# A change to a kernel

A Trainium2 kernel in raw Bass. Each change is traced through the code before it is run; then its result is given, and at the end why.

## The inputs

From the reference program:

~~~python
D_MODEL = 1024
BATCH = 1
SEQ = 256
DEPTH = 2
N_MIXERS = 2
N_POOL_LAYERS = (DEPTH + 1) // 2
N_MLA_LAYERS = DEPTH // 2
POOL_WINDOWS = (2, 4, 8, 16)
N_POOL_GROUPS = len(POOL_WINDOWS)
POOL_GROUP = D_MODEL // N_POOL_GROUPS
N_HEADS = D_MODEL // 128
QK_NOPE_DIM = 128
QK_ROPE_DIM = 64
V_HEAD_DIM = 128
Q_LORA_RANK = 3 * D_MODEL // 8
KV_LORA_RANK = D_MODEL // 8
QK_HEAD_DIM = QK_NOPE_DIM + QK_ROPE_DIM
ROPE_THETA = 10000.0
Q_BLOCK = 128
D_FF = ((8 * D_MODEL // 3 + 255) // 256) * 256
RMS_EPS = 1e-6
DEPTH_2 = 1
MEM_LEN = 256
NSA_HEADS = 8
NSA_KV_HEADS = 2
NSA_HEAD_DIM = 64
NSA_REP = NSA_HEADS // NSA_KV_HEADS
CMP_BLOCK = 32
CMP_STRIDE = 16
SEL_BLOCK = 64
N_SELECT = 16
WINDOW = 512
NSA_WIDTH = NSA_HEADS * NSA_HEAD_DIM
KV_WIDTH = NSA_KV_HEADS * NSA_HEAD_DIM
GMLP_WIDTH = 256
GMLP_GROUPS = 4
GMLP_CHUNK = 128
CONV_WIDTH = 256
CONV_TAPS = 31
MIX_WIDTH = NSA_WIDTH + GMLP_WIDTH + CONV_WIDTH
IN_WIDTH = sum(IN_SPLITS)
XATTN_HEADS = 4
D_FF_2 = 2816
def setup_inputs(seed=0):
    out = dict(first_inputs(seed))
    for name, value in second_inputs(seed + 1).items():
        if name != "x":
            out[name + "_2"] = value
    return out
def setup_inputs(seed=0):
    import zlib
    import numpy as np
    out = dict(_drawn_inputs(seed))
    spreads = {}
    factors = {'norm_mix': 2.823,
     'norm_ffn': 2.699,
     'pool_scale': 2.942,
     'mla_q_norm': 8.0,
     'mla_kv_norm': 8.0,
     'mix_norm_g_2': 3.068,
     'gmlp_ln_g_2': 8.0,
     'gmlp_ln_b_2': 8.0,
     'gmlp_bs_2': 8.0,
     'conv_dw_b_2': 3.306,
     'conv_ln_g_2': 5.937,
     'conv_ln_b_2': 7.751,
     'mix_out_g_2': 3.68,
     'xattn_norm_g_2': 8.0,
     'mem_norm_g_2': 8.0,
     'ffn_norm_g_2': 4.936,
     'ffn_dw_b_2': 5.005,
     'final_norm_g_2': 2.894}
    for name, (base, spread) in spreads.items():
        noise = np.random.default_rng([zlib.crc32(name.encode()), seed]).standard_normal(out[name].shape)
        drawn = base * np.exp(spread * noise) if base else spread * noise
        out[name] = __import__('jax').numpy.asarray(drawn.astype(out[name].dtype))
    for name, factor in factors.items():
        out[name] = (out[name] * factor).astype(out[name].dtype)
    return out
~~~

## The kernel

This version passes the check below. Parts that the changes do not touch are left out, as marked.

~~~python
from contextlib import ExitStack
import numpy as np
import concourse.bass as bass
from concourse import mybir
F32 = mybir.dt.float32
F32R = mybir.dt.float32r
I32 = mybir.dt.int32
ACT = mybir.ActivationFunctionType
ALU = mybir.AluOpType
AX = mybir.AxisListType
P = 128
SEQ = 256
NT = SEQ // P
D = 1024
KD = D // P
HALF = 512
EPS = 1e-6
ROOT_D = 2.0 ** -5
assert D * ROOT_D ** 2 == 1.0
# ... lines 20 to 22 left out
NG = len(POOL_WINDOWS)
EDGE = max(POOL_WINDOWS)
# ... lines 25 to 27 left out
QLR = 384
# ... lines 29 to 39 left out
NSA_SCALE = float(DH) ** -0.5
CMP_BLOCK = 32
CMP_STRIDE = 16
NCMP = (SEQ - CMP_BLOCK) // CMP_STRIDE + 1
CMP_KT = CMP_BLOCK * DH // P
GW = 256
GG = 4
CW_ = 256
TAPS = 31
PAD = TAPS - 1
# ... lines 50 to 56 stand in the diff
KEY_BLOCKS = ((0, 2), (2, 2), (4, 1), (5, 1), (6, 2))
NKB = len(KEY_BLOCKS)
XSCALE = float(XHD) ** -0.5
GELU_C = 0.044715
GELU_S = float(np.sqrt(2.0 / np.pi))
WOUT_ORDER = (2, 3, 0, 1)
VECTOR_TAPS = [(k, c) for k in range(TAPS) for c in range(2)]
BATCHES = ((0, 0, 0, 4), (0, 1, 0, 4), (1, 0, 0, 2), (1, 0, 2, 2), (1, 1, 0, 2), (1, 1, 2, 2))
HEADS_DONE = [sum(GROUPS * x[3] for x in BATCHES[:b]) for b in range(len(BATCHES) + 1)]
C_MIX0, C_MIX1, C_FFN = 0, 8, 16
C_QN, C_KVN = 32, 35
# ... lines 68 to 86 left out
def constants():
# ... lines 88 to 104 left out
    for g, win in enumerate(POOL_WINDOWS):
# ... lines 106 to 113 left out
def weight_blocks(w):
# ... lines 115 to 130 left out
    def rowpair(name, src, i):
        halves(name, rows(src)[:, 2 * i:2 * i + 2, :], 2, D)
# ... lines 133 to 148 left out
    for b, a in enumerate((HEADS * NOPE, 0, HEADS // 2 * NOPE)):
        halves(f"uq{b}", rows(w["mla_w_uq"][0])[:, :, a:a + HALF], 3, HALF)
    mem(2)
    halves("ukv", w["mla_w_ukv"][0].rearrange("p (k c) -> p k c", k=2), 2, D)
# ... lines 153 to 186 left out
def build(nc, w, consts, bands, columns_in, positions_in, out):
    blocks = weight_blocks(w)
    names = [b[0] for b in blocks]
    at = {name: names.index(name) for name in names}
# ... lines 191 to 201 left out
    with ExitStack() as ctx:
        def sb(name, shape, dt=F32):
            return ctx.enter_context(nc.sbuf_tensor(name, shape, dt))
        def sem(name):
            return ctx.enter_context(nc.semaphore(name))
# ... lines 207 to 209 left out
        xt = sb("x_tok", [P, NT, D])
        xhl = sb("xhl", [P, 2, KD, SEQ], F32R)
        xh, xl = xhl[:, 0, :, :], xhl[:, 1, :, :]
        mh = sb("mh", [P, KD, SEQ], F32R)
        ml = sb("ml", [P, KD, SEQ], F32R)
        km = sb("k_mem", [P, KD, SEQ])
        vm = sb("v_mem", [P, NT, D])
# ... lines 217 to 223 left out
        gain = sb("gain", [P, D])
        junk = sb("junk", [P, HALF])
        ss = sb("ss", [P, 16, NT, 2])
        st1 = sb("st1", [P, 16, NT])
        st2 = sb("st2", [P, 16, NT])
        rstd = sb("rstd", [P, 16, NT])
        mhalf = sb("mhalf", [P, 16])
# ... lines 231 to 253 left out
        pscale = at_("pscale", [1, D])
        draw = [at_(f"draw{s}", [P, D], off=(0 if s == 0 else None)) for s in range(3)]
        dh = [at_(f"dh{s}", [P, D], F32R) for s in range(3)]
        dl = [at_(f"dl{s}", [P, D], F32R) for s in range(3)]
# ... lines 258 to 266 left out
        XN = 9 * D * 4
        xn = at_("xn", [P, NT, D], off=XN)
# ... lines 269 to 297 left out
        vx = at_("vx", [P, VGL], off=XN + D * 4)
        vxh, vxl = at_("vxh", [P, VGL], F32R), at_("vxl", [P, VGL], F32R)
        yn = at_("yn", [P, NT, D], off=XN)
# ... lines 301 to 319 left out
        bank = [ctx.enter_context(nc.psum_tensor(f"bank{i}", [P, HALF], F32)) for i in range(8)]
        raw_full = [sem(f"raw_full{s}") for s in range(3)]
        hi_done, lo_done, block_used = sem("hi_done"), sem("lo_done"), sem("block_used")
# ... lines 323 to 329 left out
        first_lo = sem("first_lo")
        x_tile = [sem(f"x_tile{t}") for t in range(NT)]
        pool_part, pool_hi, pool_lo = [sem("pool_part0"), sem("pool_part1")], sem("pool_hi"), sem("pool_lo")
        con_loaded, band_loaded = sem("con_loaded"), sem("band_loaded")
        mem_loaded, pscale_loaded = sem("mem_loaded"), sem("pscale_loaded")
        col_loaded = sem("col_loaded")
        gain_loaded, pos_loaded = sem("gain_loaded"), sem("pos_loaded")
        last_gain_loaded = sem("last_gain_loaded")
# ... lines 338 to 346 stand in the diff
        scaled = sem("scaled")
        rope_a, rope_s = sem("rope_a"), sem("rope_s")
        ds_out, mla_sq, mla_rs, mla_scaled = sem("ds_out"), sem("mla_sq"), sem("mla_rs"), sem("mla_scaled")
        cq_t, cq_hi, cq_lo = sem("cq_t"), sem("cq_hi"), sem("cq_lo")
        kr_done, kr_t, kr_out = sem("kr_done"), sem("kr_t"), sem("kr_out")
        qk_mm, qk_out = sem("qk_mm"), sem("qk_out")
        v_mm, v_out, v2_out = sem("v_mm"), sem("v_out"), sem("v2_out")
        qr_done, qr_t, qr_out = sem("qr_done"), sem("qr_t"), sem("qr_out")
# ... lines 355 to 395 left out
        def _(sp):
# ... lines 397 to 403 left out
            def ffn(layer):
                n0, m0 = at[f"ffn{layer}"], STEPS * layer
# ... lines 406 to 423 left out
                if layer == 0:
                    sp.dma_start(memt[:, :, :], mem_dram).then_inc(mem_loaded, 16)
                    sp.dma_start(gain[:, :], w["norm_final"].rearrange("(a d) -> a d", a=1).to_broadcast([P, D])) \
# ... lines 427 to 437 left out
            for t in range(NT):
                sp.dma_start(xt[:, t, :], x_dram[:, t, :]).then_inc(x_tile[t], 16)
# ... lines 440 to 443 left out
            for i, (v, (ks, cs_), src) in enumerate(blocks[0][2]):
# ... lines 445 to 449 left out
            while n < NB:
# ... lines 451 to 453 left out
                else:
                    if n == at["z_kcvc"] + 6:
# ... lines 456 to 461 left out
                    if n == at["z_vsw"]:
                        sp.wait_ge(t_done, KD // 2 * 6)
                        z = NSA_HEADS * DH
                        last = slice((KD - 1) * P, D)
# ... lines 466 to 478 left out
        def _(act):
            junk_writer = [None]
            def junk_for(signal, count, width):
                if junk_writer[0] is not None:
                    act.wait_ge(*junk_writer[0])
                junk_writer[0] = (signal, count)
                return junk[:, 0:width]
            def hi(n):
# ... lines 487 to 489 left out
                if n >= 3:
                    act.wait_ge(block_used, n - 2)
# ... lines 492 to 494 left out
            def hi_half(n, half):
                if half == 0:
                    act.wait_ge(raw_full[n % 3], 32 * (n // 3 + 1))
                    act.wait_ge(block_used, n - 2)
                part = slice(half * D, (half + 1) * D)
                ins = act.activation(wh[n % 3][:, part], raw[n % 3][:, part], ACT.Copy)
                if half == 1:
                    ins.then_inc(hi_done, 1)
            def squares(q, src, ready, first):
                for t in range(NT):
                    for c in range(2):
                        if ready is not None:
                            act.wait_ge(ready, first + 2 * t + c)
                        act.activation(junk_for(sq_done, 4 * q + 2 * t + c + 1, HALF),
                                       src[:, t, c * HALF:(c + 1) * HALF], ACT.Square, scale=ROOT_D,
                                       accum_out=ss[:, q, t, c:c + 1]).then_inc(sq_done, 1)
            def normalise_first(q):
                act.wait_ge(rstd_done, NT * q + 1)
                for c in range(2):
                    cs_ = slice(c * HALF, (c + 1) * HALF)
                    act.activation(xn[:, 0, cs_], xt[:, 0, cs_], ACT.Copy, scale=rstd[:, q, 0:1]).then_inc(xn_act, 1)
# ... lines 516 to 522 left out
            def mem_block(i):
                n = at[f"mem{i}"]
                act.wait_ge(block_used, n + 1)
# ... lines 526 to 534 left out
            def ffn(layer, before):
# ... lines 536 to 540 left out
                def step(j, i, jj):
# ... lines 542 to 549 left out
                    if layer < 2:
                        act.activation(th[s][:, :], gs[:, :], ACT.Tanh, scale=0.5).then_inc(tanh_done, 1)
                    else:
                        last_tap(0, gs, cg[s])
                    act.wait_ge(block_used, n + 1)
# ... lines 555 to 563 left out
                    if layer == 2:
# ... lines 565 to 567 left out
                        act.activation(th[s][:, :], cg[s][:, :], ACT.Tanh, scale=0.5).then_inc(tanh_done, 1)
# ... lines 569 to 597 left out
            def square(q, n, src, t, c):
                act.activation(junk_for(sq_done, 4 * q + n + 1, HALF), src[:, t, c * HALF:(c + 1) * HALF], ACT.Square,
                               scale=ROOT_D, accum_out=ss[:, q, t, c:c + 1]).then_inc(sq_done, 1)
# ... lines 601 to 605 left out
            for half in range(2):
                split_t(0, xh, C_MIX0, 0, range(2 * half, 2 * half + 2), 2 * half)
                act.wait_ge(pool_scaled, 3 + half)
                part = slice(half * D, (half + 1) * D)
                act.activation(wh[0][:, part], raw[0][:, part], ACT.Copy).then_inc((pool_hi, hi_done)[half], 1)
            split_t(0, xh, C_MIX0, 0, range(4, 8), 4)
            hi(1)
            for n, (t, c) in enumerate(((0, 0), (1, 0), (0, 1), (1, 1))):
                act.wait_ge(res_done, n + 1)
# ... lines 615 to 625 left out
            act.wait_ge(block_used, at["down1"] + 1)
# ... lines 627 to 629 left out
            for t in range(NT):
                act.activation(junk_for(mla_sq, t + 1, QLR), ds[:, t, 0:QLR], ACT.Square,
                               accum_out=mst[:, 0, 0, t:t + 1]).then_inc(mla_sq, 1)
            after("down1")
            act.wait_ge(block_used, at["down2"] + 1)
# ... lines 635 to 637 left out
            for t in range(NT):
                act.activation(junk_for(mla_sq, t + 3, KVR), ds[:, t, QLR:QLR + KVR], ACT.Square,
                               accum_out=mst[:, 0, 1, t:t + 1]).then_inc(mla_sq, 1)
            after("down2")
            for f in range(4):
                act.wait_ge(cq_t, f // 2 + 1)
                act.activation(xh[:, f, :], bank[4 + f // 2][:, (f % 2) * SEQ:(f % 2 + 1) * SEQ], ACT.Copy,
                               scale=col[:, C_QN + f:C_QN + f + 1]).then_inc(cq_hi, 1)
            mem_block(1)
            after("mem1")
            def heads_out(dst, i):
                if i % 2:
                    act.wait_ge(block_used, at[f"uq{i // 2 + 1}"] + 1)
# ... lines 651 to 694 left out
            for h in range(HEADS):
# ... lines 696 to 699 left out
                if h == 0:
                    act.wait_ge(v_mm, 3)
                    act.activation(vv[:, 0, HALF:D], bank[VALUE_BANK[2]][:, :], ACT.Copy).then_inc(v2_out, 1)
# ... lines 703 to 716 left out
            squares(5, xt, res_done, 13)
            squares(6, xt, gained, 1)
# ... lines 719 to 727 left out
            act.wait_ge(block_used, at["z_gt"] + 1)
            act.activation(e1[:, :], bank[5][:, :], ACT.Tanh, scale=0.5).then_inc(z_out, 1)
            after("z_gt")
            for i in range(2):
                act.wait_ge(block_used, at[f"z_q{i}"] + 1)
# ... lines 733 to 739 left out
            act.wait_ge(block_used, at["z_ksw"] + 1)
# ... lines 741 to 746 left out
            def nsa_exp(b, g):
# ... lines 748 to 752 left out
                for j in range(n):
                    h = g * REP + j0 + j
                    act.activation(s2[g][:, j * keys:(j + 1) * keys], bank[g][:, j * keys:(j + 1) * keys], ACT.Exp,
                                   scale=NSA_SCALE, bias=nst[:, 1, t, br, h:h + 1],
                                   accum_out=nst[:, 2, t, br, h:h + 1]).then_inc(n_exp, 1)
# ... lines 758 to 762 left out
            def gelu_square(i):
                act.wait_ge(block_used, at[("z_v", "z_u")[i]] + 1)
                act.wait_ge(*((hc_done, 1) if i == 0 else (gz_d, 3)))
                act.activation(e1[:, :], bank[3][:, :], ACT.Square).then_inc(gz_a, 1)
            def gelu_tanh(i):
                act.wait_ge(gz_d, 3 * i + 2)
                act.activation(e1[:, :], e2[:, :], ACT.Tanh, scale=GELU_S).then_inc(gz_a, 1)
            nsa_exp(0, 0)
            act.wait_ge(block_used, at["z_vsw"] + 1)
# ... lines 772 to 775 left out
            for t in range(NT):
                act.activation(gate[:, t, :], bank[(7, 3)[t]][:, 2 * P:VGL], ACT.Tanh, scale=0.5).then_inc(gl_a, 1)
            after("z_vsw")
            act.wait_ge(block_used, at["z_kcvc"] + 1)
# ... lines 780 to 794 left out
            act.activation(hg[:, 0, :], hs, ACT.Square).then_inc(cmp_a, 1)
            act.wait_ge(cmp_d, 2)
            act.activation(hg[:, 1, :], hg[:, 2, :], ACT.Tanh, scale=GELU_S).then_inc(cmp_a, 1)
# ... lines 798 to 805 left out
            for g in range(GROUPS):
                rows_ = slice(g * DH, (g + 1) * DH)
                ins = act.activation(kcm[rows_, g, :], bank[2][rows_, 64:64 + NCMP], ACT.Copy, scale=0.5)
            ins.then_inc(cmp_out, 1)
            after("z_u")
            def y_squares(s, a, b):
                for t in range(NT):
                    act.activation(junk_for(y_sq, 2 * s + t - 1, b - a), yn[:, t, a:b], ACT.Square,
                                   accum_out=lst[:, 32 + 2 * s + t:33 + 2 * s + t]).then_inc(y_sq, 1)
# ... lines 815 to 819 left out
            act.activation(cm[1], cm[0], ACT.Exp, scale=NSA_SCALE).then_inc(cm_e, 1)
# ... lines 821 to 830 left out
            act.activation(e1[:, :], e2[:, :], ACT.Tanh, scale=0.5).then_inc(cv_a, 1)
# ... lines 832 to 838 left out
            for t in range(NT):
                act.wait_ge(y_nsa, t + 1)
                act.activation(junk_for(y_sq, 5 + t, HALF), yn[:, t, 0:HALF], ACT.Square,
                               accum_out=lst[:, 32 + t:33 + t]).then_inc(y_sq, 1)
# ... lines 843 to 847 left out
            squares(7, xt, res_done, 17)
            after(f"wout{WOUT_ORDER[3]}")
            def x_q(h):
                act.wait_ge(block_used, at[f"xq{h}"] + 1)
# ... lines 852 to 855 left out
            def x_exp(h):
                act.wait_ge(a_max, h + 1)
                for t in range(NT):
                    act.activation(sx[h % 2][:, t, :], bank[4 + h % 2][:, t * SEQ:(t + 1) * SEQ], ACT.Exp,
                                   scale=xsc[:, t:t + 1], bias=xst[:, h, 1, t:t + 1], accum_out=xst[:, h, 2, t:t + 1]) \
# ... lines 861 to 867 left out
            def x_o(h):
                act.wait_ge(ao_mm, h + 1)
                act.activation(mh[:, 2 * h:2 * h + 2, :].rearrange("p a s -> p (a s)"), bank[7][:, :], ACT.Copy) \
# ... lines 871 to 874 left out
            for h in range(1, XHEADS + 1):
                if h >= 2:
                    after(("xq2", "xq3", "xo0")[h - 2])
                if h + 1 < XHEADS:
                    x_q(h + 1)
                x_pt(h - 1)
                if h < XHEADS:
                    x_exp(h)
# ... lines 883 to 889 stand in the diff
            def last_square(t, c):
                act.wait_ge(res_done, 25 + 2 * t + c)
                act.activation(junk_for(sq_done, 4 * 9 + 2 * t + c + 1, HALF), xt[:, t, c * HALF:(c + 1) * HALF],
                               ACT.Square, scale=ROOT_D, accum_out=ss[:, 9, t, c:c + 1]).then_inc(sq_done, 1)
            def last_scale(t, c):
                cs_ = slice(c * HALF, (c + 1) * HALF)
                act.wait_ge(rstd_done, NT * 9 + t + 1)
                act.wait_ge(gained, 4 + 2 * t + c + 1)
                act.activation(xn[:, t, cs_], xn[:, t, cs_], ACT.Copy, scale=rstd[:, 9, t:t + 1]) \
# ... lines 899 to 906 left out
        def _(dve):
            order = [0]
            def then(ins):
                order[0] += 1
                ins.then_inc(dve_order, 1)
                dve.wait_ge(dve_order, order[0])
# ... lines 913 to 919 left out
            def split_t(e, hi_, lo_, c0, banks, ks=range(KD), done=0):
                for i, k in enumerate(ks):
# ... lines 922 to 927 left out
            def lo_half(n, half):
                part = slice(half * D, (half + 1) * D)
                dve.wait_ge(hi_done, n + 1)
                ins = dve.tensor_tensor(wl[n % 3][:, part], raw[n % 3][:, part], wh[n % 3][:, part].bitcast(F32),
                                        ALU.subtract)
                if half == 1:
                    ins.then_inc(lo_done, 1)
            def normalise(q, src=xt, dst=xn):
                for t in range(1 if q in SHARED else 0, NT):
                    dve.wait_ge(rstd_done, NT * q + t + 1)
                    for c in range(2):
                        cs_ = slice(c * HALF, (c + 1) * HALF)
                        dve.tensor_scalar(dst[:, t, cs_], src[:, t, cs_], rstd[:, q, t:t + 1], None, ALU.mult) \
                           .then_inc(xn_done, 1)
            def residual(r, last, count, between=None, where=(NT - 1, 1)):
                for t in range(NT):
                    for c in range(2):
                        if (t, c) == where and between is not None:
                            between()
                        part = xt[:, t, c * HALF:(c + 1) * HALF]
                        if (t, c) == (NT - 1, 1):
                            dve.wait_ge(last, count)
                        else:
                            dve.wait_ge(bank_sum, 3 * r + 2 * t + c + 1)
                        dve.tensor_tensor(part, bank[2 * t + c][:, :], part, ALU.add).then_inc(res_done, 1)
            def times_gain():
                for t in range(NT):
                    for c in range(2):
                        part = xt[:, t, c * HALF:(c + 1) * HALF]
                        dve.wait_ge(sq_done, 4 * 5 + 2 * t + c + 1)
                        dve.tensor_tensor(part, part, gain[:, c * HALF:(c + 1) * HALF], ALU.mult).then_inc(gained, 1)
            def times_rstd():
                for t in range(NT):
                    dve.tensor_scalar(xt[:, t, :], xt[:, t, :], rstd[:, 5, t:t + 1], None, ALU.mult) \
                       .then_inc(scaled, 1)
            def last_gain(t, c):
                cs_ = slice(c * HALF, (c + 1) * HALF)
                dve.wait_ge(res_done, 4 * 6 + 2 * t + c + 1)
                dve.tensor_tensor(xn[:, t, cs_], xt[:, t, cs_], gain[:, cs_], ALU.mult).then_inc(gained, 1)
            def last_norm(q):
                for t, c in ((0, 1), (1, 0), (1, 1)):
                    last_gain(t, c)
                dve.wait_ge(rstd_done, NT * q + 2)
                dve.wait_ge(gained, 7)
                dve.tensor_scalar(xn[:, 1, 0:HALF], xn[:, 1, 0:HALF], rstd[:, q, 1:2], None, ALU.mult) \
# ... lines 973 to 976 left out
            def ffn(layer, before):
                n0, m0 = at[f"ffn{layer}"], STEPS * layer
                def step(j, i, jj):
# ... lines 980 to 985 left out
                    dve.tensor_reduce(gs[:, :], gate[:, :].rearrange("p (a s) -> p s a", a=2), AX.X, ALU.add) \
# ... lines 987 to 990 left out
                    dve.wait_ge(block_used, n + 1)
                    dve.tensor_reduce(us[:, :], both[:, :].rearrange("p (a s) -> p s a", a=2), AX.X, ALU.add) \
# ... lines 993 to 995 left out
                    if layer == 2:
                        for half, (src, dst) in enumerate(((g, cg[s]), (u, cu[s]))):
                            dve.wait_ge(conv_in, 2 * j + 1 + half)
                            for back in (1, 2):
# ... lines 1000 to 1002 left out
                                dve.scalar_tensor_tensor(
                                    out=dst[:, back:SEQ], in0=src[:, 0:SEQ - back],
                                    scalar=col[:, bass.ds(j + c, 1)], in1=dst[:, back:SEQ],
                                    op0=ALU.mult, op1=ALU.add).then_inc(conv_tap, 1)
# ... lines 1007 to 1009 left out
                    dve.scalar_tensor_tensor(out=ga[:, :], in0=th[s][:, :], scalar=1.0, in1=g,
                                             op0=ALU.add, op1=ALU.mult).then_inc(gated, 1)
# ... lines 1012 to 1050 left out
            def after(name):
                lo(at[name] + 3)
            dve.sem_inc(prod_done, 2)
            def angles():
# ... lines 1055 to 1059 left out
                dve.tensor_scalar(r1, r1, float(np.pi / 2), None, ALU.add).then_inc(rope_a, 1)
# ... lines 1061 to 1065 left out
            dve.wait_ge(rstd_done, 1)
            dve.tensor_scalar(bandr[:, 0:FRONT], band[:, 0:FRONT], rstd[:, 0, 0:1], None, ALU.mult).then_inc(pool_scaled, 1)
            dve.wait_ge(rstd_done, 2)
# ... lines 1069 to 1089 left out
            for n, (t, c) in enumerate(((0, 0), (1, 0), (0, 1), (1, 1))):
                if n < 3:
                    dve.wait_ge(bank_sum, n + 1)
                else:
                    dve.wait_ge(block_used, at["pool"] + 1)
                part = xt[:, t, c * HALF:(c + 1) * HALF]
                dve.tensor_tensor(part, bank[4 + 2 * t + c][:, :], part, ALU.add).then_inc(res_done, 1)
# ... lines 1097 to 1115 left out
            for part in range(2):
                dve.wait_ge(mla_rs, part + 1)
                for t in range(NT):
                    lat = ds[:, t, 0:QLR] if part == 0 else ds[:, t, QLR:QLR + KVR]
                    dve.tensor_scalar(lat, lat, mst[:, 3, part, t:t + 1], None, ALU.mult).then_inc(mla_scaled, 1)
# ... lines 1121 to 1151 left out
            dve.wait_ge(block_used, at["uq0"] + 1)
# ... lines 1153 to 1185 left out
            for h in range(HEADS):
                if h + 2 < HEADS:
                    mla_max(h + 2)
                if h == 0:
                    dve.wait_ge(block_used, at["ukv"] + 1)
                    dve.tensor_copy(vv[:, 1, HALF:D], bank[VALUE_BANK[3]][:, :]).then_inc(v2_out, 1)
# ... lines 1192 to 1243 left out
            def gelu_in(i):
                dve.wait_ge(gz_a, 2 * i + 1)
                dve.tensor_scalar(e3[:, :], e1[:, :], GELU_C, 1.0, ALU.mult, ALU.add).then_inc(gz_d, 1)
# ... lines 1247 to 1284 left out
            dve.tensor_scalar(gate[:, :, :], gate[:, :, :], 1.0, 0.5, ALU.add, ALU.mult).then_inc(gl_done, 1)
# ... lines 1286 to 1289 left out
            for a in range(2):
# ... lines 1291 to 1294 left out
                dve.tensor_tensor(fl[:, a, :, :, :], src, pe_, ALU.add).then_inc(fl_done, 1)
# ... lines 1296 to 1311 left out
            dve.tensor_scalar(hg[:, 3, :], hg[:, 0, :], GELU_C, 1.0, ALU.mult, ALU.add).then_inc(cmp_d, 1)
# ... lines 1313 to 1316 left out
            dve.scalar_tensor_tensor(out=hg[:, 3, 0:half], in0=hg[:, 1, 0:half], scalar=1.0, in1=hs[:, 0:half],
                                     op0=ALU.add, op1=ALU.mult).then_inc(cmp_d, 1)
            def per_head(ap):
                return ap.rearrange("p (a n) -> p a n", a=1).to_broadcast([DH, REP, NCMP])
            for g in range(GROUPS):
                c = half + g * NCMP
                dve.scalar_tensor_tensor(out=hvr[:, g * REP * NCMP:(g + 1) * REP * NCMP]
                                         .rearrange("p (a n) -> p a n", a=REP), in0=per_head(hg[:, 1, c:c + NCMP]),
                                         scalar=1.0, in1=per_head(hs[:, c:c + NCMP]), op0=ALU.add, op1=ALU.mult)                    .then_inc(cmp_d, 1)
# ... lines 1326 to 1332 left out
            dve.tensor_tensor(vg, vg, lng[:, 0, 1:2, :].to_broadcast([P, NT, GW]), ALU.add).then_inc(vn_done, 1)
# ... lines 1334 to 1347 left out
            for g in range(GG):
                c = g * GW // GG
                dve.scalar_tensor_tensor(out=yn[:, :, 512 + c:512 + c + GW // GG],
                                         in0=bank[3][:, :].rearrange("p (t c) -> p t c", t=NT)[:, :, c:c + GW // GG],
                                         scalar=bsc[:, g:g + 1], in1=uu[:, :, c:c + GW // GG], op0=ALU.add,
# ... lines 1353 to 1366 left out
            for g in range(GROUPS):
# ... lines 1368 to 1370 left out
                then(dve.tensor_tensor(m3(cm[2])[:, :, g * REP:(g + 1) * REP, :], sc_g, bias, ALU.add))
# ... lines 1372 to 1376 left out
            then(dve.tensor_reduce(mx, m2(cm[2]), AX.X, ALU.add))
# ... lines 1378 to 1397 left out
            dve.tensor_tensor(e2v, e3v, lng[:, 1, 1:2, :].to_broadcast([P, NT, GW]), ALU.add) \
# ... lines 1399 to 1406 left out
            dve.scalar_tensor_tensor(out=yn[:, :, 768:1024], in0=e1[:, :].rearrange("p (t c) -> p t c", t=NT),
                                     scalar=1.0, in1=e2v, op0=ALU.add, op1=ALU.mult).then_inc(cy_done, 1)
# ... lines 1409 to 1424 left out
            residual(4, block_used, at[f"wout{WOUT_ORDER[3]}"] + 1)
# ... lines 1426 to 1440 left out
            def x_o(h):
                dve.wait_ge(ao_hi, h + 1)
                dve.tensor_tensor(ml[:, 2 * h:2 * h + 2, :].rearrange("p a s -> p (a s)"), bank[7][:, :],
                                  mh[:, 2 * h:2 * h + 2, :].rearrange("p a s -> p (a s)").bitcast(F32),
# ... lines 1445 to 1447 left out
            dve.wait_ge(rstd_done, NT * 8)
            dve.tensor_scalar(xsc[:, :], rstd[:, 7, :], XSCALE, None, ALU.mult).then_inc(x_scale, 1)
            dve.wait_ge(x_scale, 1)
            x_max(0)
            x_norm(0)
            for h in range(1, XHEADS + 1):
                if h >= 2:
                    after(("xq2", "xq3", "xo0")[h - 2])
                if h < XHEADS:
                    x_max(h)
                    x_norm(h)
# ... lines 1459 to 1465 stand in the diff
            ffn(2, "xo3")
            dve.wait_ge(last_gain_loaded, 16)
            residual(6, down_done, 3 + 3 * STEPS, lambda: last_gain(0, 0))
            last_norm(9)
        @block.gpsimd
        def _(pool):
            order = [0]
            def then(ins):
                order[0] += 1
                ins.then_inc(pool_order, 1)
                pool.wait_ge(pool_order, order[0])
            def inverse_rms(q, last=(2, 4)):
                for t in range(NT):
                    one = slice(t, t + 1)
                    pool.wait_ge(sq_done, 4 * q + last[t])
                    then(pool.tensor_scalar(st1[:, q, one], ss[:, q, t, 0:1], ss[:, q, t, 1:2], EPS, ALU.add, ALU.add))
                    pool.tensor_tensor(rstd[:, q, one], st1[:, q, one], mhalf[:, 0:1], ALU.pow).then_inc(rstd_done, 1)
            def inverse_rms_after_norm():
                for t in range(NT):
                    one = slice(t, t + 1)
                    r = rstd[:, 5, one]
                    pool.wait_ge(sq_done, 4 * 6 + 2 * t + 2)
                    then(pool.tensor_scalar(st1[:, 6, one], ss[:, 6, t, 0:1], ss[:, 6, t, 1:2], r, ALU.add, ALU.mult))
                    then(pool.tensor_scalar(st1[:, 6, one], st1[:, 6, one], r, EPS, ALU.mult, ALU.add))
                    then(pool.tensor_tensor(st2[:, 6, one], st1[:, 6, one], mhalf[:, 0:1], ALU.pow))
                    pool.tensor_tensor(rstd[:, 6, one], st2[:, 6, one], r, ALU.mult).then_inc(rstd_done, 1)
            then(pool.memset(mhalf[:, :], -0.5))
            pool.memset(ksw[:, :, :, :], 0.0).then_inc(ksw_zero, 1)
            inverse_rms(0)
            pool.wait_ge(hi_done, 1)
            pool.tensor_tensor(wl[0][:, D:2 * D], raw[0][:, D:2 * D], wh[0][:, D:2 * D].bitcast(F32), ALU.subtract) \
                .then_inc(lo_done, 1)
            inverse_rms(1, (3, 4))
# ... lines 1499 to 1505 left out
            then(pool.tensor_scalar(kk, ang, float(1.0 / (2 * np.pi)), magic, ALU.mult, ALU.add))
            then(pool.tensor_scalar(kk, kk, -magic, None, ALU.add))
            rest = 2 * np.pi
            src = ang
            for bits in (2 ** 5, 2 ** 14, 2 ** 23, None):
                part = float(np.float32(rest)) if bits is None else float(np.floor(rest * bits) / bits)
                rest -= part
                then(pool.tensor_scalar(cs[:, :, 0:32], kk, -part, None, ALU.mult))
                then(pool.tensor_tensor(r0, cs[:, :, 0:32], src, ALU.add))
                src = r0
            pool.sem_inc(rope_a, 1)
            inverse_rms(2)
# ... lines 1518 to 1520 left out
            inverse_rms(3)
            for part, width in ((0, QLR), (1, KVR)):
                pool.wait_ge(mla_sq, 2 * part + 2)
                then(pool.tensor_scalar(mst[:, 1, part, :], mst[:, 0, part, :], 1.0 / width, EPS, ALU.mult, ALU.add))
                pool.tensor_tensor(mst[:, 3, part, :], mst[:, 1, part, :], mhalf[:, 0:NT], ALU.pow).then_inc(mla_rs, 1)
            inverse_rms(4)
            inverse_rms(5)
# ... lines 1528 to 1532 left out
            for i, name in enumerate(("gmlp_ln_g_2", "gmlp_ln_b_2", "conv_ln_g_2", "conv_ln_b_2")):
# ... lines 1534 to 1542 left out
            def layer_norm_rstd(i, src, dst):
                pool.wait_ge(vn_done, 2 if i == 0 else 5)
                var = lst[:, src:src + 4].rearrange("p (t b) -> p t b", b=2)[:, :, 1]
                then(pool.tensor_scalar(lst[:, 16 + 2 * i:18 + 2 * i], var, 1.0, 4.0 * EPS if i == 0 else EPS,
                                        ALU.mult, ALU.add))
                pool.tensor_tensor(lst[:, dst:dst + 2], lst[:, 16 + 2 * i:18 + 2 * i], mhalf[:, 0:NT], ALU.pow) \
# ... lines 1549 to 1551 left out
            for s in range(2):
                a = 2 * s
                pool.wait_ge(y_sq, a + 2)
                then(pool.tensor_scalar(lst[:, 56 + a:58 + a], lst[:, 34 + a:36 + a], 1.0 / 256, 4.0 * EPS, ALU.mult,
                                        ALU.add))
                pool.tensor_tensor(lst[:, 50 + a:52 + a], lst[:, 56 + a:58 + a], mhalf[:, 0:NT], ALU.pow).then_inc(y_rs, 1)
            for t in range(NT):
                pool.wait_ge(y_sq, 5 + t)
                then(pool.tensor_scalar(lst[:, 54 + t:55 + t], lst[:, 32 + t:33 + t], 1.0 / 512, EPS, ALU.mult, ALU.add))
                pool.tensor_tensor(lst[:, 48 + t:49 + t], lst[:, 54 + t:55 + t], mhalf[:, 0:1], ALU.pow) \
                    .then_inc(y_rs, 1)
            pool.wait_ge(o_all, 2 * len(BATCHES))
# ... lines 1564 to 1570 stand in the diff
            def three(outp, a_hi, a_lo, b_hi, b_lo, start, stop, **kw):
                pe.matmul(outp, a_hi, b_hi, start=start, stop=False, **kw)
                pe.matmul(outp, a_hi, b_lo, start=False, stop=False, **kw)
                return pe.matmul(outp, a_lo, b_hi, start=False, stop=stop, **kw)
            def weights(name, k, c):
                n = at[name]
                pe.wait_ge(lo_done, n + 1)
                return k_view(wh[n % 3], k, c), k_view(wl[n % 3], k, c)
            def turn(src, banks, ks=range(KD), ready=None):
# ... lines 1580 to 1600 left out
            def columns(name, b, a_hi, a_lo, between=None, slices=2, ks=range(KD), middle=None):
                h_, l_ = weights(name, KD, slices * P)
                for f in range(slices):
                    if f == 1 and between is not None:
                        between()
                    for k in ks:
# ... lines 1607 to 1609 left out
                        ins = three(bank[b][:, f * SEQ:(f + 1) * SEQ], h_[:, k, fs], l_[:, k, fs], a_hi[:, k, :],
                                    a_lo[:, k, :], k == 0, k == KD - 1)
                if ks[-1] == KD - 1:
                    ins.then_inc(block_used, 1)
            def tokens(name, b, width, a_hi, a_lo, at_col=None):
                h_, l_ = weights(name, KD, width)
                for t in range(NT):
                    for k in range(KD):
                        c = width * t if at_col is None else at_col
                        bb = b if at_col is None else b + t
                        ins = three(bank[bb][:, c:c + width], a_hi[:, k, t * P:(t + 1) * P],
                                    a_lo[:, k, t * P:(t + 1) * P], h_[:, k, :], l_[:, k, :], k == 0, k == KD - 1)
                ins.then_inc(block_used, 1)
            def row_block(name, i, a_hi, a_lo, first, last, tiles=range(NT), through=True, cols=range(2)):
                h_, l_ = weights(name, 2, D)
                for t in tiles:
                    for c in cols:
                        for kk_ in range(2):
                            ins = three(bank[2 * t + c][:, :], a_hi[:, 2 * i + kk_, t * P:(t + 1) * P],
                                        a_lo[:, 2 * i + kk_, t * P:(t + 1) * P], h_[:, kk_, c * HALF:(c + 1) * HALF],
                                        l_[:, kk_, c * HALF:(c + 1) * HALF], first and kk_ == 0, last and kk_ == 1)
                        if last and (t, c) != (NT - 1, 1):
                            ins.then_inc(bank_sum, 1)
                if through:
                    ins.then_inc(block_used, 1)
            def mem_block(i, between=None, ks=range(KD), middle=None):
                if i > 0:
                    pe.wait_ge(mem_out, i)
                if i < NKB:
                    columns(f"mem{i}", 7, mh, ml, between, KEY_BLOCKS[i][1], ks, middle)
                else:
                    tokens(f"mem{i}", 7, 2 * P, mh, ml)
            def norm(i, rs):
                pe.wait_ge(res_done, rs)
                turn(xn, 0, ready=normalised(i))
            def first_product(n, b, e):
                pe.wait_ge(lo_done, n + 1)
                for of_lo in (False, True):
                    for k in range(KD):
                        pe.wait_ge(t_lo if of_lo else t_hi, KD * e + k + 1)
                        for half in range(2):
                            o = bank[b][:, half * SEQ:(half + 1) * SEQ]
                            a = (2 * k + half) * P
                            for w_ in ((wh,) if of_lo else (wh, wl)):
                                opens = not of_lo and k == 0 and half == 0 and w_ is wh
                                ins = pe.matmul(o, w_[n % 3][:, a:a + P], (xl if of_lo else xh)[:, k, :], start=opens,
                                                stop=True, skip_group_check=True)
                ins.then_inc(block_used, 1)
            def ffn(layer, e):
                n0, m0 = at[f"ffn{layer}"], STEPS * layer
                def first_up():
                    def first(k, x_, w_, of_lo, opens):
                        for half in range(2):
                            a = (2 * k + half) * P
                            ins = pe.matmul(bank[4 + half][:, of_lo * SEQ:(of_lo + 1) * SEQ], w_[n0 % 3][:, a:a + P],
                                            x_[:, k, :], start=opens, stop=True, skip_group_check=True)
                            if of_lo and k == KD - 1:
                                ins.then_inc((gate_done, block_used)[half], 1)
# ... lines 1668 to 1679 left out
                def up(j, jj):
# ... lines 1681 to 1685 left out
                    for half in range(2):
                        for k in range(KD):
                            a = (2 * k + half) * P
                            pe.matmul(banks[half][:, :].rearrange("p (a s) -> p a s", a=2), wh[ns][:, a:a + P],
                                      xhl[:, :, k, :], start=k == 0, stop=False, skip_group_check=True)
                    pe.wait_ge(lo_done, n + 1)
                    for half in range(2):
                        for k in range(KD):
                            a = (2 * k + half) * P
                            ins = pe.matmul(banks[half][:, 0:SEQ], wl[ns][:, a:a + P], xh[:, k, :], start=False,
                                            stop=k == KD - 1, skip_group_check=True)
                        ins.then_inc((gate_done, block_used)[half], 1)
                def down_part(jj, t, c, first, last):
                    s = (m0 + jj) % 3
                    return three(bank[2 * t + c][:, :], hh[s][:, t * P:(t + 1) * P], hl[s][:, t * P:(t + 1) * P],
                                 dh[s][:, c * HALF:(c + 1) * HALF], dl[s][:, c * HALF:(c + 1) * HALF],
                                 first, last, skip_group_check=True)
# ... lines 1703 to 1711 left out
                def last_downs():
# ... lines 1713 to 1722 left out
                    for i, (t, c, js) in enumerate(parts):
# ... lines 1724 to 1732 left out
                        if js == (end,):
                            ins.then_inc(bank_sum, 1)
# ... lines 1735 to 1761 left out
            for t in range(NT):
                pe.wait_ge(x_tile[t], 16)
                pe.wait_ge(pool_scaled, t + 1)
                for k in range(KD):
# ... lines 1766 to 1768 left out
                    part, a = ((slice(o, o + P + EDGE), e0), (slice(o + P, o + SEQ), d1))[t]
                    ins = pe.matmul(bank[k // 2][:, part], xt[:, t, k * P:(k + 1) * P],
                                    bandr[:, a:a + part.stop - part.start], start=t == 0 and k % 2 == 0, stop=True,
                                    skip_group_check=True)
# ... lines 1773 to 1776 left out
            h_, l_ = k_view(wh[0], 2 * NG, 256), k_view(wl[0], 2 * NG, 256)
# ... lines 1778 to 1794 left out
            for t in range(NT):
                pool_pass(0, t, xh, l_).then_inc(bank_sum, 1)
            pe.wait_ge(t_hi, 8)
            pe.wait_ge(hi_done, 1)
            for t in range(NT):
# ... lines 1800 to 1805 left out
                pool_pass(1, t, xh, l_).then_inc((bank_sum, block_used)[t], 1)
# ... lines 1807 to 1814 left out
            for b in range(2):
                h_, l_ = weights(f"down{b}", 4, QLR)
# ... lines 1817 to 1828 left out
                ins.then_inc(block_used, 1)
# ... lines 1830 to 1838 left out
            h_, l_ = weights("uq0", 3, HALF)
# ... lines 1840 to 1845 left out
            ins.then_inc(block_used, 1)
            pe.wait_ge(cq_lo, 4)
            for b in (1, 2):
                h_, l_ = weights(f"uq{b}", 3, HALF)
                for i in range(HEADS // 2):
# ... lines 1851 to 1857 left out
                    if i % 2:
                        ins.then_inc((qk_mm, block_used)[i // 2], 1)
# ... lines 1860 to 1867 left out
            h_, l_ = weights("ukv", 1, 2048)
# ... lines 1869 to 1914 left out
            def mla_pv(h):
# ... lines 1916 to 1924 left out
                pe.matmul(b[:, o + P:o + SEQ], vv[:, 1, h * P:(h + 1) * P], pt[h % 2][:, SEQ:SEQ + P], start=False,
                          stop=True, skip_group_check=True).then_inc(o_mm, 1)
# ... lines 1927 to 1935 left out
            mla_values(3).then_inc(block_used, 1)
# ... lines 1937 to 1962 left out
            def columns_half(name, b, f):
                h_, l_ = weights(name, KD, 2 * P)
# ... lines 1965 to 1968 left out
                if f == 1:
                    ins.then_inc(block_used, 1)
            def tokens_half(name, b, t, a_hi, a_lo):
                h_, l_ = weights(name, KD, 2 * P)
# ... lines 1973 to 1975 left out
                if t == 1:
                    ins.then_inc(block_used, 1)
# ... lines 1978 to 2001 left out
            def nsa_pv(b, g):
# ... lines 2003 to 2006 left out
                for j in range(n):
                    h = g * REP + j0 + j
                    for kt in range(t + 1):
                        i = j * (t + 1) + kt
                        c = br * P + g * DH
                        ins = pe.matmul(bank[4 + br][:, h * DH:(h + 1) * DH], p2[g][:, i * P:(i + 1) * P],
                                        vsw[:, kt, c:c + DH], start=(g, j0 + j, kt) == (0, 0, 0), stop=kt == t,
                                        skip_group_check=True)
# ... lines 2015 to 2025 left out
            def vsw_half(t):
                h_, l_ = weights("z_vsw", KD - 1, VGL)
                for k in range(KD):
                    if k < KD - 1:
                        hk, lk = h_[:, k, :], l_[:, k, :]
# ... lines 2031 to 2034 left out
                    ins = three(bank[(7, 3)[t]][:, 0:VGL], xh[:, k, tok], xl[:, k, tok], hk, lk, k == 0, k == KD - 1)
                if t == 1:
                    ins.then_inc(block_used, 1)
# ... lines 2038 to 2073 left out
            tokens_half("mem7", 7, 0, mh, ml)
# ... lines 2075 to 2085 left out
            for g in range(GG):
                c = g * GW // GG
                ins = pe.matmul(bank[3][:, :].rearrange("p (t c) -> p t c", t=NT)[:, :, c:c + GW // GG], wst[:, g, :],
                                vg[:, :, c:c + GW // GG], start=True, stop=True, skip_group_check=True)
# ... lines 2090 to 2109 left out
            tokens_half("mem7", 7, 1, mh, ml)
# ... lines 2111 to 2116 left out
            tokens_half("mem8", 7, 0, mh, ml)
# ... lines 2118 to 2132 left out
            tokens_half("mem8", 7, 1, mh, ml)
            pe.wait_ge(t_lo, KD * 6 + 4)
            pe.wait_ge(comp_in, NT)
            row_block("wout2", 2, xh, xl, True, False, (1,), False)
            row_block("wout3", 3, xh, xl, False, False, (1,), False)
            pe.wait_ge(y_scaled, 6)
            turn(yn, 4, range(4))
            row_block("wout2", 2, xh, xl, True, False, (0,))
            row_block("wout3", 3, xh, xl, False, False, (0,))
            pe.wait_ge(t_lo, KD * 7)
            row_block("wout0", 0, xh, xl, False, False)
            row_block("wout1", 1, xh, xl, False, True)
            pe.wait_ge(mem_out, 9)
            turn(xt, 4, ready=lambda half: pe.wait_ge(res_done, 17 + half))
# ... lines 2147 to 2178 left out
            first_product(at["xq0"], QUERY_BANK[0], 7)
            x_q(1)
            x_scores(0)
            for h in range(XHEADS):
                if h + 2 < XHEADS:
                    x_q(h + 2)
                else:
                    pe.wait_ge(q_out, XHEADS)
                    pe.wait_ge(ao_lo, h - 1)
                    row_block(f"xo{h - 2}", h - 2, mh, ml, h == 2, False)
                x_pt(h)
                if h + 1 < XHEADS:
                    x_scores(h + 1)
                else:
                    pe.wait_ge(ao_lo, h)
                    row_block("xo2", 2, mh, ml, False, False, (0,), False)
# ... lines 2195 to 2201 stand in the diff
            norm(5, 24)
            ffn(2, 8)
INPUTS = (
    "x", "norm_final", "pool_w", "pool_scale", "mla_w_down",
    "mla_w_uq", "mla_w_ukv", "mla_w_o", "ffn_w_gate", "ffn_w_up", "ffn_w_down", "mem_2",
    "w_in_2", "cmp_w1_2", "cmp_w2_2", "gmlp_ln_g_2", "gmlp_ln_b_2", "gmlp_ws_2",
    "gmlp_bs_2", "conv_ln_g_2", "conv_ln_b_2", "w_out_2",
    "xattn_wq_2", "xattn_wk_2", "xattn_wv_2", "xattn_wo_2",
    "ffn_w_up_2", "ffn_w_down_2", "final_norm_g_2",
)
def kernel(**inputs):
# ... lines 2213 to 2231 left out
    out = nc.dram_tensor("out_x", (1, SEQ, D), F32, kind="ExternalOutput").ap()
# ... lines 2233 to 2235 left out
~~~

## The check

Each version is built for the chip and then run in the instruction-level simulator with its race detector on. The run must end, and the outputs must be finite and agree with the reference within bounds. A version can fail by a data race, a semaphore race, a deadlock, NaN or inf, wrong values, a read of memory that it has not written, or a refusal by the build. The simulator fills memory that was never written with NaN and refuses most reads of bytes that still belong to an earlier tile.

## Change 1, to the kernel above

~~~diff
--- before.py
+++ after.py
@@ -50,7 +50,7 @@
 XHEADS = 4
 VGL = 2 * P + 24
 WARM_PRODUCTS, WARM_POOL, WARM_BETWEEN = 8, 3, 3
-WARM_ENTRY = 9
+WARM_ENTRY = 7
 TURNED, SHARED = (1, 2, 3, 4, 6, 8), (1, 4, 6, 8)
 QUERY_BANK = (0, 1, 0, 1)
 XHD = D // XHEADS
@@ -338,9 +338,10 @@
         taps_halved = sem("taps_halved")
         pool_scaled = sem("pool_scaled")
         sq_done, rstd_done = sem("sq_done"), sem("rstd_done")
+        half_added, half_squared = sem("half_added"), sem("half_squared")
         res_done, xn_done, xn_act = sem("res_done"), sem("xn_done"), sem("xn_act")
         t_done, t_hi, t_lo = sem("t_done"), sem("t_hi"), sem("t_lo")
-        bank_sum = sem("bank_sum")
+        bank_sum, last_half = sem("bank_sum"), sem("last_half")
         gained = sem("gained")
         mem_out = sem("mem_out")
         region_free = sem("region_free")
@@ -883,7 +884,15 @@
                 x_o(h - 1)
             after("xo1")
             after("xo2")
-            squares(8, xt, res_done, 21)
+            for n, (t, c) in enumerate(((0, 0), (0, 1), (1, 0))):
+                act.wait_ge(res_done, 21 + n)
+                square(8, n, xt, t, c)
+            for half in range(2):
+                act.wait_ge(*((half_added, 1) if half == 0 else (res_done, 24)))
+                act.activation(junk_for(half_squared if half == 0 else sq_done, (1, 4 * 8 + 4)[half], SEQ),
+                               xt[:, 1, HALF + half * SEQ:HALF + (half + 1) * SEQ], ACT.Square, scale=ROOT_D,
+                               accum_out=(ss[:, 8, 1, 1:2], ss[:, 15, 0, 0:1])[half]) \
+                   .then_inc((half_squared, sq_done)[half], 1)
             normalise_first(8)
             split_t(8, xh, C_FN2, 0)
             ffn(2, "xo3")
@@ -1459,7 +1468,17 @@
                 x_o(h - 1)
             after("xo1")
             second = at["ffn2"] + 1
-            residual(5, block_used, at["xo3"] + 1, lambda: lo_half(second, 0), (0, 1))
+            for t, c in ((0, 0), (0, 1), (1, 0)):
+                if (t, c) == (0, 1):
+                    lo_half(second, 0)
+                part = xt[:, t, c * HALF:(c + 1) * HALF]
+                dve.wait_ge(bank_sum, 3 * 5 + 2 * t + c + 1)
+                dve.tensor_tensor(part, bank[2 * t + c][:, :], part, ALU.add).then_inc(res_done, 1)
+            for half in range(2):
+                part = xt[:, 1, HALF + half * SEQ:HALF + (half + 1) * SEQ]
+                dve.wait_ge(*((last_half, 1) if half == 0 else (block_used, at["xo3"] + 1)))
+                dve.tensor_tensor(part, bank[3][:, half * SEQ:(half + 1) * SEQ], part, ALU.add) \
+                   .then_inc((half_added, res_done)[half], 1)
             dve.sem_inc(region_free, 1)
             norm(8, 8, C_FN2)
             lo_half(second, 1)
@@ -1564,7 +1583,15 @@
             pool.dma_start(gain[:, :], w["final_norm_g_2"].rearrange("(a d) -> a d", a=1).to_broadcast([P, D])) \
                 .then_inc(last_gain_loaded, 16)
             inverse_rms(7)
-            inverse_rms(8)
+            pool.wait_ge(sq_done, 4 * 8 + 2)
+            then(pool.tensor_scalar(st1[:, 8, 0:1], ss[:, 8, 0, 0:1], ss[:, 8, 0, 1:2], EPS, ALU.add, ALU.add))
+            pool.tensor_tensor(rstd[:, 8, 0:1], st1[:, 8, 0:1], mhalf[:, 0:1], ALU.pow).then_inc(rstd_done, 1)
+            pool.wait_ge(sq_done, 4 * 8 + 3)
+            then(pool.tensor_scalar(st2[:, 8, 1:2], ss[:, 8, 1, 0:1], EPS, None, ALU.add))
+            pool.wait_ge(half_squared, 1)
+            pool.wait_ge(sq_done, 4 * 8 + 4)
+            then(pool.tensor_scalar(st1[:, 8, 1:2], ss[:, 8, 1, 1:2], ss[:, 15, 0, 0:1], st2[:, 8, 1:2], ALU.add, ALU.add))
+            pool.tensor_tensor(rstd[:, 8, 1:2], st1[:, 8, 1:2], mhalf[:, 0:1], ALU.pow).then_inc(rstd_done, 1)
             inverse_rms(9)
         @block.tensor
         def _(pe):
@@ -2195,7 +2222,15 @@
                 x_pv(h)
             row_block("xo2", 2, mh, ml, False, False, (1,))
             pe.wait_ge(ao_lo, XHEADS)
-            row_block("xo3", 3, mh, ml, False, True)
+            row_block("xo3", 3, mh, ml, False, True, (0,), False)
+            row_block("xo3", 3, mh, ml, False, True, (1,), False, (0,))
+            h_, l_ = weights("xo3", 2, D)
+            for half in range(2):
+                a, b = HALF + half * SEQ, HALF + (half + 1) * SEQ
+                for kk_ in range(2):
+                    ins = three(bank[3][:, half * SEQ:(half + 1) * SEQ], mh[:, 6 + kk_, P:SEQ], ml[:, 6 + kk_, P:SEQ],
+                                h_[:, kk_, a:b], l_[:, kk_, a:b], False, kk_ == 1, skip_group_check=True)
+                ins.then_inc((last_half, block_used)[half], 1)
             for _ in range(WARM_ENTRY):
                 pe.matmul(bank[6][:, :].rearrange("p (a s) -> p a s", a=4), identr[:, :],
                           maskr[:, :].rearrange("p (a s) -> p a s", a=1).to_broadcast([P, 4, P]), start=True, stop=True)
~~~

### Trace

1. The hunks in order.
- Hunk 1: `WARM_ENTRY` goes from 9 to 7, the count of warm-up matmuls into `bank[6]`.
- Hunk 2: new semaphores `half_added`, `half_squared`, `last_half`.
- Hunk 3 (ScalarE): `squares(8, ...)` becomes three `square` calls and two 256-column squares of `xt[:, 1, 512:1024]`; touches `junk`, `ss[:, 8]`, `ss[:, 15, 0, 0:1]`, `res_done`, `half_added`, `half_squared`, `sq_done`.
- Hunk 4 (VectorE): `residual(5, ...)` is unrolled; the add from `bank[3]` is split into columns 0:256 and 256:512, waiting on `last_half` and `block_used`.
- Hunk 5 (GpSimd): `inverse_rms(8)` is written out, using `st1`, `st2[:, 8, 1:2]`, `ss[:, 15, 0, 0:1]`, `rstd[:, 8]`.
- Hunk 6 (TensorE): `row_block("xo3", ...)` is split into tile 0, tile 1 with c = 0, and two 256-column halves of `bank[3]`.

2. TensorE counts. The first call, `row_block("xo3", 3, mh, ml, False, True, (0,), False)`, has `last` True, so (0,0) and (0,1) each do `ins.then_inc(bank_sum, 1)`; `through` False gives no `block_used`. The second call runs (1,0) into `bank[2]` and increments `bank_sum` once. That is three increments, 16, 17, 18, matching `3 * 5 + 2 * t + c + 1` in hunk 4. The half loop increments `last_half` once and `block_used` once, so `block_used` still reaches `at["xo3"] + 1`. Do the operands match the old (1,1) block? `mh[:, 2*3 + kk_, 128:256]` equals `mh[:, 6 + kk_, P:SEQ]`; weight columns 512:768 and 768:1024 go to bank columns 0:256 and 256:512. All matmuls have `start` False as before, adding to the group that `xo0` opened with `h == 2`. The arithmetic is unchanged.

3. TensorE order on `bank[3]`. Half 0: `kk_` = 0, 1, three matmuls each, six into `bank[3][:, 0:256]`; the sixth carries `last_half` to 1. Half 1: six more into `bank[3][:, 256:512]`; the sixth carries `block_used`. No `pe.wait_ge` stands between the halves: `weights("xo3", 2, D)` with its `lo_done` wait comes before the loop. So the half 1 matmuls follow the `last_half` increment directly. The output covers 128 partitions (stationary `mh[..., P:SEQ]` has 128 columns), so all four quadrants of `bank[3]` are written.

4. VectorE on `bank[3]`. After the three adds from banks 0, 1, 2, half 0 runs `dve.wait_ge(last_half, 1)` and then `dve.tensor_tensor(part, bank[3][:, 0:256], part, ALU.add)` on all 128 partitions. Can this read overlap TensorE's writes to `bank[3][:, 256:512]`? The read is ordered after half 0's matmuls only. The half 1 matmuls wait on nothing VectorE increments: `half_added` is waited on only by ScalarE in hunk 3, and TensorE's next wait on `res_done` is `norm(5, 24)`, after the halves. In the other direction, VectorE waits for `block_used` only before its half 1 read. Neither side is ordered against the other. The bank is `[P, HALF]` fp32, 512 × 4 = 2048 bytes, one physical bank; both column ranges lie in it. The Trainium skill, "PSUM — Partial Sum Buffer", states that two engines on the same bank and quadrant collide even at disjoint columns, and that semaphores must guard by bank and quadrant, not by address. The old code waited for `block_used` at `at["xo3"] + 1` before any read of `bank[3]`; that wait now guards the second half only. This is an unordered TensorE write against a VectorE read in one bank, and the design aims at exactly that overlap.

5. Banks 0 to 2. The add from `bank[0]` waits `bank_sum` 16 while TensorE writes bank 1; bank 1 waits 17 while TensorE writes bank 2; bank 2 waits 18 while TensorE writes bank 3. Each read is of a finished bank distinct from the one being written. The Trainium skill, "TensorE: Matmul & The Clock Gate", states that matmuls complete in program order, so the increment on the last one covers its group.

6. VectorE counts and neighbours. `res_done` goes 21, 22, 23 for the three full adds; half 0 increments `half_added`; half 1 brings `res_done` to 24. `lo_half(second, 0)` stays before (0,1). The two half adds touch `xt[:, 1, 512:768]` and `xt[:, 1, 768:1024]`, disjoint, each with one PSUM input. Does `res_done` 24 cover the half 0 write for later readers? For `normalise(8)` it is covered through `half_added`, `half_squared` and `rstd_done`, which leads to GpSimd's waits in step 8.

7. ScalarE. n = 0, 1, 2 wait `res_done` 21, 22, 23, and `square(8, n, ...)` registers `sq_done` 33, 34, 35 with `junk_for`. Half 0 waits `half_added` 1, then `junk_for` waits (`sq_done`, 35) and registers (`half_squared`, 1). Half 1 waits `res_done` 24, then (`half_squared`, 1), and registers (`sq_done`, 36); its increment makes 36. `last_square` later starts with 37 after waiting 36. The `junk` writes are chained. Is `ss[:, 15, 0, 0:1]` free? `ss` is `[P, 16, NT, 2]`, so index 15 is in bounds; printed uses take q from 0 to 9. Any use in the left-out lines cannot be seen. Its writer is the half 1 activation.

8. GpSimd. Tile 0 waits `sq_done` 34 and repeats the old formula. Tile 1 waits 35, writes `st2[:, 8, 1:2] = ss[:, 8, 1, 0] + EPS` under `then`, waits `half_squared` 1 and `sq_done` 36, and forms `ss[:,8,1,1] + ss[:,15,0,0] + st2[:,8,1]`. That is 512 + 256 + 256 columns plus EPS, the full mean since `ROOT_D` squared times D is 1. All operands are fp32 in SBUF; two pointer scalars of one dtype already appear in `inverse_rms_after_norm`, and both are written before the read by the waits just listed. The printed other use of `st2` is index 6. `rstd_done` rises twice, to 17 and 18.

9. Deadlock and semaphore races. Each new semaphore has one increment and waits for 1. The chain TensorE, `last_half`, VectorE, `half_added`, ScalarE, `half_squared`, GpSimd has no edge back to TensorE before `block_used`. `sq_done` at 36 still comes from ScalarE alone. Three more semaphores come out of the 256 on the core, of which some are reserved. The warm-up change removes two self-contained matmuls into `bank[6]` with no increment attached.

10. Weighing. Counts, operands and values close in steps 2 and 5 to 9. A fault remains: the VectorE read of `bank[3][:, 0:256]` after `last_half` has no order against the six matmuls writing `bank[3][:, 256:512]`. The missing order holds on every schedule, although overlap in time depends on timing. The check counts a PSUM bank conflict as a data race. The remaining doubt is whether the detector tracks banks rather than bytes, since the byte ranges are disjoint; the Trainium skill does not say. The forecast is a PSUM bank conflict on `bank[3]`.

Verdict before the run: it fails with a data race (chance of passing: 17 in 100).

### Result

The version failed with a data race.

~~~text
PsumBankConflict: PSUM bank conflict (core 0): DVE READ(bank3) and the earlier PE WRITE(bank3) both use PSUM bank 3, partitions 0-31, and nothing orders them: the earlier instruction is PE instruction #4023 and engine DVE is only synchronized with PE instructions through #4017.
Prior Instruction I-8055 :  PE Matmult out=[dt.float32@bank3_set+256:[[512, 128], [1, 256]]] in=[dt.float32r@wh1_set+1792:[[2048, 128], [1, 256]], dt.float32r@ml_set+1920:[[2048, 128], [1, 128]]] start_tensor_calc=False stop_tensor_calc=True tile_size=(128, 128) tile_position=(0, 0)  update:S[block_used]++1
Current Instruction I-3212 : DVE TensorTensor wait:S[last_half]>=1 out=[dt.float32@x_tok_set+1536:[[2048, 128], [1, 256]]] in=[dt.float32@bank3_set:[[512, 128], [1, 256]], dt.float32@x_tok_set+1536:[[2048, 128], [1, 256]]] op=AluOpType.add  update:S[half_added]++1
~~~

## Trying a fix

Step 4 found this: DVE, synchronized through PE #4017 by `last_half`, reads `bank3`; PE #4023, I-8055, carries `block_used` and writes it at +256. This repair ends PE writes to `bank3` before `last_half`; `bank[7]`, drained by `ao_lo`, can take the rest without losing all of the overlap.

~~~diff
--- before.py
+++ after.py
@@ -1477,6 +1477,10 @@
             for half in range(2):
                 part = xt[:, 1, HALF + half * SEQ:HALF + (half + 1) * SEQ]
-                dve.wait_ge(*((last_half, 1) if half == 0 else (block_used, at["xo3"] + 1)))
-                dve.tensor_tensor(part, bank[3][:, half * SEQ:(half + 1) * SEQ], part, ALU.add) \
+                if half == 0:
+                    dve.wait_ge(last_half, 1)
+                else:
+                    then(dve.tensor_tensor(part, bank[3][:, SEQ:2 * SEQ], part, ALU.add))
+                    dve.wait_ge(block_used, at["xo3"] + 1)
+                dve.tensor_tensor(part, bank[(3, 7)[half]][:, 0:SEQ], part, ALU.add) \
                    .then_inc((half_added, res_done)[half], 1)
             dve.sem_inc(region_free, 1)
@@ -2226,9 +2230,9 @@
             row_block("xo3", 3, mh, ml, False, True, (1,), False, (0,))
             h_, l_ = weights("xo3", 2, D)
+            three(bank[3][:, :], mh[:, 6, P:SEQ], ml[:, 6, P:SEQ], h_[:, 0, HALF:D], l_[:, 0, HALF:D], False, True)
             for half in range(2):
                 a, b = HALF + half * SEQ, HALF + (half + 1) * SEQ
-                for kk_ in range(2):
-                    ins = three(bank[3][:, half * SEQ:(half + 1) * SEQ], mh[:, 6 + kk_, P:SEQ], ml[:, 6 + kk_, P:SEQ],
-                                h_[:, kk_, a:b], l_[:, kk_, a:b], False, kk_ == 1, skip_group_check=True)
+                ins = three(bank[(3, 7)[half]][:, 0:SEQ], mh[:, 7, P:SEQ], ml[:, 7, P:SEQ],
+                            h_[:, 1, a:b], l_[:, 1, a:b], half == 1, True, skip_group_check=True)
                 ins.then_inc((last_half, block_used)[half], 1)
             for _ in range(WARM_ENTRY):
~~~

The last write to `bank[3]` now carries `last_half`; only `bank[7]` is written while VectorE reads `bank[3]`. Its own read waits for `block_used`, and `res_done` 24 holds later TensorE work. The extra add is ordered by `then`, and the sum keeps every product. The risks are an unprinted use of `bank[7]`, the accumulation after a closed group, and a fault in the split statistics that the first message hid; these look small. Chance of passing: 85 in 100.

The patched version passed the check.

The run confirms that `bank[3]` and `bank[7]` are ordered, and that the counts and values still hold; the patched version was not run on a chip. The patch cures the fault. It gives up overlap: three matmuls, not six, follow `last_half`, and VectorE makes one more add. "only `bank[7]` is written while VectorE reads `bank[3]`" is false: nothing holds the warm-up matmuls into `bank[6]` behind those reads. They are later TensorE work that `res_done` 24 does not hold; that wait holds only what follows them.

## Why change 1 failed

The rule that decides the case comes from the Trainium skill, "PSUM — Partial Sum Buffer": engines are kept apart by bank and quadrant, not by address. Before the change, `residual` waited for `block_used` before any read of `bank[3]`. A chip could be harmed by the failing version wherever the read and the writes overlap in time: that page reports error 1004 and mostly wrong data for a reader overlapping a TensorE write at disjoint columns.

The trace in hindsight. The forecast was right. Steps 3 and 4 decided it, and both hold. The result settles the doubt in step 10: for two engines in PSUM the detector tracks bank and partitions, not bytes, and the page that step 4 names gives the same rule for the chip. Step 7 could not see the left-out lines for other uses of `ss[:, 15, 0, 0:1]` and said so; step 8 rested on the printed uses of `st2`. The patched version keeps both slots and passes. The trace named no second fault.

To carry over. When a change splits a matmul output so that a reader can start early, check that the part being read and the part still being written lie in different PSUM banks or quadrants; disjoint columns of one bank and quadrant need an order between the two engines: either the read waits for the matmuls still to come, or those matmuls wait for the read.
